# A change to a kernel

A Trainium2 kernel in raw Bass. Each change is traced through the code before it is run; then its result is given, and at the end why.

## The inputs

From the reference program:

~~~python
D_MODEL = 1024
BATCH = 1
SEQ = 256
DEPTH = 2
D_MIX = D_MODEL
D_FF = 2816
NORM_EPS = 1e-6
CONV_W = 4
A_WIDTH = 384
A_HEADS = 6
A_HEAD_DIM = A_WIDTH // A_HEADS
LRU_C = 8.0
B_WIDTH = 384
B_HEADS = 6
B_HEAD_DIM = B_WIDTH // B_HEADS
B_GROUPS = 2
B_STATE = 128
B_CHUNK = 128
B_CONV_DIM = B_WIDTH + 2 * B_GROUPS * B_STATE
B_IN = B_WIDTH + B_CONV_DIM + B_HEADS
C_WIDTH = 256
C_GROUPS = 4
C_GROUP_DIM = C_WIDTH // C_GROUPS
C_CHUNK = 128
IN_COLS = 2 * A_WIDTH + B_IN + 2 * C_WIDTH
DEPTH_2 = 1
SSM_WIDTH = D_MODEL // 2
SSM_GROUP = 16
SSM_GROUPS = SSM_WIDTH // SSM_GROUP
SSM_STATE = 64
DT_MIN = 1e-3
DT_MAX = 1e-1
CONV_CH = D_MODEL // 2
CONV_K = 3
HEAD_DIM = 64
N_HEADS = (D_MODEL // 2) // HEAD_DIM
N_KV_HEADS = 2
GQA = N_HEADS // N_KV_HEADS
ATTN_WIDTH = N_HEADS * HEAD_DIM
KV_WIDTH = N_KV_HEADS * HEAD_DIM
CMP_BLOCK = 32
SEL_BLOCK = 64
N_SELECT = 16
WINDOW = 512
CMP_HIDDEN = 256
Q_CHUNK = 64
FORCE_SCORE = 1e4
NSA_BRANCHES = 3
MIX_BRANCHES = 3
RMS_EPS = 1e-6
def setup_inputs(seed=0):
    out = dict(first_inputs(seed))
    for name, value in second_inputs(seed + 1).items():
        if name != "x":
            out[name + "_2"] = value
    return out
def setup_inputs(seed=0):
    import zlib
    import numpy as np
    out = dict(_drawn_inputs(seed))
    spreads = {}
    factors = {'lru_b_r': 26.412,
     'lru_b_i': 8.0,
     'sgu_ln_g': 3.511,
     'sgu_ln_b': 8.0,
     'mix_norm_g_2': 5.507,
     'ssm_lam_re_2': 200.0,
     'q_norm_g_2': 64.0,
     'k_norm_g_2': 64.0,
     'cmp_pe_2': 49.232,
     'ffn_norm_g_2': 45.578,
     'ssm_lam_im_2': 64.0,
     'ssm_b_re_2': 64.0,
     'ssm_b_im_2': 64.0,
     'ssm_c_re_2': 64.0,
     'ssm_c_im_2': 64.0,
     'ssm_d_2': 4.507,
     'ssm_log_dt_2': 64.0,
     'ssm_w_glu_2': 3.823,
     'cmp_w1_2': 4.454,
     'cmp_w2_2': 4.01}
    for name, (base, spread) in spreads.items():
        noise = np.random.default_rng([zlib.crc32(name.encode()), seed]).standard_normal(out[name].shape)
        drawn = base * np.exp(spread * noise) if base else spread * noise
        out[name] = jnp.asarray(drawn.astype(out[name].dtype))
    for name, factor in factors.items():
        out[name] = (out[name] * factor).astype(out[name].dtype)
    return out
~~~

## The kernel

This version passes the check below. Parts that the changes do not touch are left out, as marked.

~~~python
import concourse.bass as bass
from concourse import mybir
from concourse.alu_op_type import AluOpType as ALU
from contextlib import ExitStack
F32 = mybir.dt.float32
F32R = mybir.dt.float32r
ACT = mybir.ActivationFunctionType
AX = mybir.AxisListType
P = 128
S = 256
T = S // P
D = 1024
KD = D // P
FF = 2816
FT = FF // P
CH = 1024
# ... lines 17 to 19 left out
LAYERS = 2
AW, BW, CW = 384, 384, 256
AB = AW // P
XB = 7
# ... lines 24 to 29 stand in the diff
MIX2_CHUNKS = 90
PAIRS = 4
HEAD_ORDER = [4 * (i % 2) + i // 2 for i in range(2 * PAIRS)]
HELD = 4
BODY = FT - HELD
MIX2_BASE = LAYERS * LAYER_CHUNKS
FFN3_BASE = MIX2_BASE + MIX2_CHUNKS
TOTAL = FFN3_BASE + FFN_CHUNKS
FFN_BASES = [0, FFN_CHUNKS + MIX_CHUNKS]
MIX_BASE = FFN_CHUNKS
C_ZDT, C_XBC, C_REC, C_GATE, C_PAD, C_UV, C_OUT = 0, 4, 11, 14, 17, 18, 22
# ... lines 41 to 43 left out
OUT_ORDER = [0, 1, 2, 3, 4, 5, 6, 7]
D_Q, D_KVC, D_NG, D_U, D_KV, D_U3, D_MIXED = 0, 4, 8, 9, 12, 16, 17
W1_CHUNK = [D_MIXED + c for c in (0, 1, 3, 4, 6, 7, 9, 10)]
EARLY = [(i, b) for i in range(KD) for b in range(3)][:18]
# ... lines 48 to 54 stand in the diff
CHANNEL_CHUNK += [D_ROUNDS + c for c in range(20, 26)]
D_CONV, E_CHUNK = CHANNEL_CHUNK[:12], CHANNEL_CHUNK[12:]
D_B = [D_ROUNDS + c for c in (3, 8, 13, 18)]
SPLIT_AFTER = {0: [6], 1: [7], 2: [8], 3: [9, 10], 4: [11], 5: [12], 6: [13], 7: [14, 15], 8: [16], 9: [17],
               10: [18], 11: [19, 20], 12: [21], 13: [22], 14: [23], 15: [24, 25]}
SPLIT_AFTER = {r: [D_ROUNDS + c for c in cs] for r, cs in SPLIT_AFTER.items()}
LATE = {}
# ... lines 62 to 64 left out
D_PAD = D_ROUNDS + 26 + len(LATE)
D_OUT = D_PAD + 1
TWO_PI_EXACT = 6.283185307179586
TWO_PI = 6.283185
# ... lines 69 to 71 left out
    at, out = 0, {}
# ... lines 73 to 81 left out
PN, NPN = columns(("cw", 12), ("ssm_d", 4), ("lre", 16), ("lim", 16), ("ldt", 16), ("c", 1024), ("q_g", HD),
# ... lines 83 to 88 left out
    def inc(self, ins):
        ins.then_inc(self.sem, 1)
        self.k += 1
    def wait(self, eng, k):
        eng.wait_ge(self.sem, self.base + k)
    def end(self, name=""):
        assert self.k == self.per, (name, self.k, self.per)
class Place:
    def __init__(self, rounds, base, widths=None):
        self.rounds, self.base, self.widths = rounds, base, widths or {}
    def slot(self, c):
        return (self.base + c) % RING
    def count(self, c):
        return self.rounds * RING + (self.base + c + 1)
    def loaded(self, c):
        return (self.rounds + ((self.base + c) // RING + 1)) * 16
    def later(self, rounds):
        return Place(self.rounds + rounds, self.base, self.widths)
# ... lines 107 to 111 left out
JOB = {name: k + 1 for k, name in enumerate(JOBS)}
BANK = {name: k % 4 for k, name in enumerate(BANKED)}
BY_DVE = ["cs", "xtok0", "xtok1"] + [f"csb{h}" for h in range(HEADS)] + ["sgu0", "sgu1"]
# ... lines 115 to 121 stand in the diff
BANK2.update((name, 4 + k % 4) for k, name in enumerate(CHANNELS[:AHEAD]))
# ... lines 123 to 129 stand in the diff
    _turn = [f"pt{_r - 1}"] if _r else []
    _new = [f"sc{_r}", f"bu{_r}"]
    _channel = [CHANNELS[AHEAD + _r]]
    _cmp = [["pct"], ["co0", "co1"]] if _r == 0 else [[], []]
    BANKED2 += _new + _cmp[0] + _turn + _channel + _cmp[1]
    BANK2.update(zip(_new + (_cmp[0] + _turn), [SCORES, INPUTS, TURNED]))
    BANK2.update(zip(_channel + _cmp[1], [SPARE if _r % 2 else CHANNEL, SPARE, TURNED]))
    BY_ACT2 += _turn + _new[:1] + _cmp[0] + (_channel if AHEAD + _r >= 12 or (AHEAD + _r) % 3 == 0 else []) + _cmp[1]
    BY_DVE2 += ([f"bu{_r + 1}"] if _r + 1 < ROUNDS else []) + (_channel if AHEAD + _r < 12 and (AHEAD + _r) % 3 else [])
    JOBS2 += (_new if _r % 4 != 3 else _new[:1]) + _cmp[0] + _turn + _cmp[1] + ([f"pv{_r - 2}"] if _r >= 2 else []) + ([f"y5{_r - 1}"] if _r and _r % 2 == 0 else [])
# ... lines 140 to 154 left out
JOB2 = {name: k + 1 for k, name in enumerate(JOBS2)}
def block_program(nc, stream, x_in, pf_a, pf_b, pm, pm2, out, spilled):
    ctx = ExitStack()
    with ctx:
# ... lines 159 to 176 left out
        par = sb("par", [P, NPM])
        ident = sb("ident", [P, P])
# ... lines 179 to 188 left out
        small = sb("small", [P, 2])
        scope = ExitStack()
        def m1(name, shape, dt=F32):
            return scope.enter_context(nc.sbuf_tensor(name, shape, dt))
# ... lines 193 to 231 left out
        qT = m1("qT", [P, PAIRS, S])
        kT = m1("kT", [P, 2, 2, S])
        xchi, xclo = m1("xchi", [P, 2, 16, 16], F32R), m1("xclo", [P, 2, 16, 16], F32R)
        otok = m1("otok", [P, T, 512])
# ... lines 236 to 239 left out
        cc, cvt = m1("cc", [P, S]), m1("cvt", [P, S])
        sm = m1("sm", [P, 2, 2, S])
        pT = m1("pT", [P, 2, 512])
        pcT = m1("pcT", [P, T, P])
        pc = m1("pc", [P, T, 8, 16])
# ... lines 245 to 251 stand in the diff
        tokens_f = m1("tokens_f", [P, S])
        identr, maskr = m1("identr", [P, P], F32R), m1("maskr", [P, P], F32R)
        mask8 = m1("mask8", [P, 8])
        cmask = m1("cmask", [P, T, 2, 8])
        ngate = m1("ngate", [P, T * 24])
        s5p = m1("s5p", [P, 8, 16])
# ... lines 258 to 260 left out
        magic = m1("magic", [P, 2])
# ... lines 262 to 267 left out
        minus_cre = par[:, NPN + 4 * S:NPN + 6 * S]
# ... lines 269 to 362 left out
        job2, evac2, vec2 = one("job"), one("evac"), one("vec")
# ... lines 364 to 369 left out
        turns_stored, turns_loaded = sem("turns_stored"), [sem(f"turns_loaded{i}") for i in range(2)]
# ... lines 371 to 384 left out
        def split_lo(dve, place, cs):
            for c in cs:
                cols = used(place, c)
                dve.wait_ge(hi_ready, place.count(c))
                nc.vector.tensor_tensor(chunk(wlo, place, c)[:, cols], chunk(raw, place, c)[:, cols], chunk(whi, place, c)[:, cols].bitcast(F32),
                                        ALU.subtract).then_inc(lo_ready, 1)
# ... lines 391 to 397 left out
        def product(o, lhi, llo, rhi, rlo, start, stop):
            return [nc.tensor.matmul(o, lhi, rhi, start=start, stop=False),
                    nc.tensor.matmul(o, lhi, rlo, start=False, stop=False),
                    nc.tensor.matmul(o, llo, rhi, start=False, stop=stop)]
        def bc(ap, n):
            return ap.unsqueeze(2).broadcast_to([P, ap.shape[1], n])
# ... lines 404 to 439 left out
        def low(dve, q, g, granules):
            for i in granules:
                dve.wait_ge(xhi_ready, q * 8 + (i + 1))
                for a in range(2):
                    bank, t, k = granule(i, a)
                    ins = nc.vector.scalar_tensor_tensor(out=xlo[:, k, t * P:(t + 1) * P], in0=bank, scalar=g[:, k:k + 1],
# ... lines 446 to 568 left out
        def held(pe, at, cs, left, ready, turns):
            last = len(cs) - 1
            order = [(n, h) for n in range(last - 1) for h in range(2)] + [(n, h) for h in range(2) for n in (last - 1, last)]
            for t in range(T):
                for n, h in order:
# ... lines 574 to 577 left out
                    hi, lo = chunk(whi, at, c), chunk(wlo, at, c)
# ... lines 579 to 597 left out
        def ffn_pe(pe, n, q, place, turns):
            def head(t):
                hi, lo = [chunk(w, place, 0, 4).rearrange("p (c k n) -> p c k n", c=4, k=KD) for w in (whi, wlo)]
# ... lines 601 to 621 left out
            def columns_of(at, c, o):
                pe.wait_ge(lo_ready, at.count(c))
                hi, lo = chunk(whi, at, c), chunk(wlo, at, c)
# ... lines 625 to 634 left out
            def down(at, j, c, hidden):
                pe.wait_ge(lo_ready, at.count(c))
                pe.wait_ge(hlo_ready, hidden)
                hi, lo = chunk(whi, at, c), chunk(wlo, at, c)
# ... lines 639 to 644 left out
            def first_down(at, c, hidden):
                pe.wait_ge(lo_ready, at.count(c))
                pe.wait_ge(hlo_ready, hidden)
                hi, lo = chunk(whi, at, c), chunk(wlo, at, c)
# ... lines 649 to 684 left out
        def ffn_act(act, n, q, place, following, beside=None):
            def head(t):
                act.wait_ge(rstd_ready, q * T + (t + 1))
                nc.scalar.activation(sg[:, t, :].rearrange("p (j n) -> p j n", j=2), pairs(W[t][:, :])[:, :, 0, :], ACT.Silu,
                                     scale=xrstd[:, t:t + 1]).then_inc(sg_ready, 1)
# ... lines 690 to 792 left out
        def mix_pe(pe, q, r, place, turns):
            def done(name, ins):
                job.inc(ins)
                assert job.k == JOB[name], name
            def channels(name, c):
                begin(pe, BANKED, name)
                pe.wait_ge(lo_ready, place.count(c))
                hi, lo = chunk(whi, place, c), chunk(wlo, place, c)
                for k in range(KD):
                    m = product(bank(name, slice(0, S)), hi[:, k * P:(k + 1) * P], lo[:, k * P:(k + 1) * P],
                                xhi[:, k, :], xlo[:, k, :], k == 0, k == KD - 1)
                m[-1].then_inc(consumed, 1)
            def tokens(name, t, c, n, at=0, first=False, padded=False, last=False):
                chunks = -(-KD * n // CH)
                hi, lo = chunk(whi, place, c, chunks), chunk(wlo, place, c, chunks)
                recent = []
                for k in range(KD):
                    if k == 0 or ((k + 1) * n - 1) // CH > (k * n - 1) // CH:
                        pe.wait_ge(lo_ready, place.count(c + ((k + 1) * n - 1) // CH))
                    if first:
                        split_wait(pe, q, t, k)
                        if (t, k) == (0, KD - 1):
                            turn_scaled(pe, q, r, 1)
                    recent += product(bank(name, slice(at, at + n)), xhi[:, k, t * P:(t + 1) * P], xlo[:, k, t * P:(t + 1) * P],
                                      hi[:, k * n:(k + 1) * n], lo[:, k * n:(k + 1) * n], k == 0, k == KD - 1)
                    if padded and k == 0:
                        recent[0].then_inc(consumed, 1)
                    if last:
                        release(recent[-3:], used_up(k, n))
                return recent[-1]
# ... lines 823 to 899 left out
            def left(k, t):
                hi, lo = (yahi, yalo) if k < AB else (yhi, ylo)
# ... lines 902 to 904 left out
            for i, k in enumerate(OUT_ORDER[:-HELD]):
# ... lines 906 to 911 left out
                hi, lo = chunk(whi, place, C_OUT + i), chunk(wlo, place, C_OUT + i)
# ... lines 913 to 921 left out
        def mix_act(act, place):
            def emptied(name, ins):
                evac.inc(ins)
                assert BY_ACT[evac.k - 1] == name, name
# ... lines 926 to 1020 left out
        def mix_dve(dve, place):
            def step(ins):
                vstep.inc(ins)
                vstep.wait(dve, vstep.k)
            def conv(out_, bank_, w, b, done):
                step(nc.vector.tensor_scalar(out_, bank_, w[:, 3:4], b, ALU.mult, ALU.add))
                for late in range(1, 4):
                    ins = nc.vector.scalar_tensor_tensor(out=out_[:, late:], in0=bank_[:, 0:S - late], scalar=w[:, 3 - late:4 - late], in1=out_[:, late:],
# ... lines 1029 to 1035 left out
            def emptied(name, ins):
                vec.inc(ins)
                assert BY_DVE[vec.k - 1] == name, name
# ... lines 1039 to 1067 left out
            for t in range(T):
                ins = nc.vector.scalar_tensor_tensor(out=ad[:, t, :], in0=sp_[:, t * HEADS:(t + 1) * HEADS], scalar=-1.0, in1=ea[:, :], op0=ALU.mult, op1=ALU.mult)
# ... lines 1070 to 1118 left out
            for t in range(T):
                evac.wait(dve, BY_ACT.index(f"uv{t}") + 1)
# ... lines 1121 to 1148 left out
        def bank2(name, cols=slice(0, 512)):
            b = BANK2[name]
            return (W[b] if b < SPARE else [acc[:, 1, 512:D], acc[:, 0, 0:512], acc[:, 0, 512:D], acc[:, 1, 0:512]][b - SPARE])[:, cols]
        def begin2(pe, name):
            i = BANKED2.index(name)
            before = [other for other in BANKED2[:i] if BANK2[other] == BANK2[name]][-1:]
            if before:
                before = before[0]
                if before in BY_ACT2:
                    evac2.wait(pe, BY_ACT2.index(before) + 1)
                else:
                    vec2.wait(pe, BY_DVE2.index(before) + 1)
        def nkeys(t):
            return (t + 1) * P
        def mix2_pe(pe, q, r, place, turns):
# ... lines 1164 to 1175 stand in the diff
                chunks = -(-KD * n // CH)
                hi, lo = chunk(whi, place, c, chunks), chunk(wlo, place, c, chunks)
                recent = []
                for k in range(KD):
                    if k == 0 or ((k + 1) * n - 1) // CH > (k * n - 1) // CH:
                        pe.wait_ge(lo_ready, place.count(c + ((k + 1) * n - 1) // CH))
                    if first:
                        split_wait(pe, q, t, k)
                        if (t, k) == (0, KD - 1):
                            turn_scaled(pe, q, r, 1)
                    recent += product(bank2(name, slice(at, at + n)), xhi[:, k, t * P:(t + 1) * P], xlo[:, k, t * P:(t + 1) * P],
                                      hi[:, k * n:(k + 1) * n], lo[:, k * n:(k + 1) * n], k == 0, k == KD - 1)
                    if last:
                        release(recent[-3:], used_up(k, n))
                return recent[-1]
# ... lines 1191 to 1193 left out
            begin2(pe, "q0")
            done("q0", tokens("q0", 0, D_Q, 512, first=True))
            begin2(pe, "q1")
# ... lines 1197 to 1207 stand in the diff
            tokens("kv1", 1, D_KV, 512, last=True)
            channels("u3", D_U3)
            def channel(*at):
                for i in at:
                    channels(CHANNELS[i], CHANNEL_CHUNK[i])
            def compress(w, half):
                if half == 0:
                    begin2(pe, f"hid{w}")
# ... lines 1216 to 1227 left out
            for w in range(2):
                begin2(pe, f"hidt{w}")
                evac2.wait(pe, BY_ACT2.index(f"hid{w}") + 1)
# ... lines 1231 to 1234 left out
            for w in range(2):
                begin2(pe, f"cmp{w}")
                evac2.wait(pe, BY_ACT2.index(f"hidt{w}") + 1)
# ... lines 1238 to 1261 left out
            evac2.wait(pe, BY_ACT2.index("kct") + 1)
# ... lines 1263 to 1270 left out
            wc_ready.wait(pe, 1)
# ... lines 1272 to 1291 left out
            def states_out(pair):
                rot_ready.wait(pe, 2 * pair + 2)
# ... lines 1294 to 1296 left out
                for i in range(4):
                    for r in (2 * pair, 2 * pair + 1):
                        cre, cim = [par[:, PN["c"]][:, (2 * r + j) * 32:(2 * r + j + 1) * 32] for j in range(2)]
# ... lines 1300 to 1303 left out
            def turn(r):
                t = r % 2
                begin2(pe, f"pt{r}")
                evac2.wait(pe, BY_ACT2.index(f"sc{r}") + 1)
# ... lines 1308 to 1317 left out
            def compressed_values(t):
                begin2(pe, f"co{t}")
                evac2.wait(pe, BY_ACT2.index("pct") + 1)
                vec2.wait(pe, BY_DVE2.index("cmp1") + 1)
                done(f"co{t}", nc.tensor.matmul(bank2(f"co{t}"), pcT[:, t, :], vcs.rearrange("p h n -> p (h n)"), start=True, stop=True))
            def values(r):
                h, t = r // 2, r % 2
                evac2.wait(pe, BY_ACT2.index(f"pt{r}") + 1)
# ... lines 1326 to 1363 left out
            for i in range(KD):
# ... lines 1365 to 1367 left out
                for name, c, left, right in ((f"lin{i}", LATE[f"lin{i}"], (y5hi, y5lo), (y5hi, y5lo)), (f"br{i}", LATE[f"br{i}"], (cvhi, cvlo), (ohi, olo))):
                    begin2(pe, name)
                    pe.wait_ge(lo_ready, place.count(c))
                    if i == 0:
                        y5_split.wait(pe, 2)
                        cv_split.wait(pe, 4)
                        vec2.wait(pe, BY_DVE2.index("ot3") + 1)
# ... lines 1375 to 1380 left out
            for k in range(KD - HELD):
# ... lines 1382 to 1384 left out
                hi, lo = chunk(whi, place, c), chunk(wlo, place, c)
                for t in range(T):
                    for h in range(2):
                        cols = slice(h * 512, (h + 1) * 512)
                        ms = product(acc[:, t, cols], mxhi[:, k, t * P:(t + 1) * P], mxlo[:, k, t * P:(t + 1) * P],
                                     hi[:, cols], lo[:, cols], k == 0, False)
                        if k == 0 and t == 0 and h == 0:
                            ms[0].then_inc(consumed, 1)
                ms[-1].then_inc(consumed, 1)
# ... lines 1394 to 1458 stand in the diff
                for part in TWO_PI_PARTS:
# ... lines 1460 to 1521 stand in the diff
                assert BY_ACT2[evac2.k - 1] == name, (name, BY_ACT2[evac2.k - 1])
            def projected(c):
                act.wait_ge(consumed, place.count(c) + RING)
            def copy(name, o, i):
                emptied(name, nc.scalar.activation(o, i, ACT.Copy))
            split_hi(act, place, [4, 5])
            def load_turns(g):
                rot_ready.wait(act, 2 * g - 2)
                act.dma_start(table[g % 2].rearrange("p a b n -> p (a b n)"), spilled[g - KEPT_TURNS]).then_inc(turns_loaded[g % 2], 16)
            job2.wait(act, JOB2["q0"])
            copy("q0", xn[:, 0, 0:512], bank2("q0"))
            split_hi(act, place, range(6, 9))
            projected(D_Q + 3)
            copy("q1", xn[:, 1, 0:512], bank2("q1"))
            split_hi(act, place, [9])
            for i in range(4):
                w, h = i // 2, i % 2
                projected(D_KVC + i)
                for p in range(2):
                    rows = slice(p * HD, (p + 1) * HD)
                    src = bank2(f"kvc{i}", slice(0, S))[rows].rearrange("d (b j p) -> d j b p", b=8, p=2)[:, :, :, p]
                    ins = nc.scalar.activation(xc[rows, w, :, h * 8:h * 8 + 8], src, ACT.Copy)
# ... lines 1544 to 1554 stand in the diff
            act.wait_ge(consts2, 9)
            inputs(2)
            for w in range(2):
                xc32.wait(act, w + 1)
                xcs.inc(nc.scalar.activation(xchi[:, w], xc[:, w], ACT.Copy))
            masks.inc(nc.scalar.activation(identr[:, :], ident[:, :], ACT.Copy))
            masks.inc(nc.scalar.activation(maskr[:, :], y5t[:, 0:P], ACT.Copy))
            job2.wait(act, JOB2["kv0"])
            copy("kv0", xn[:, 0, 512:], bank2("kv0"))
            split_hi(act, place, range(18, 21))
            projected(D_KV + 3)
            copy("kv1", xn[:, 1, 512:], bank2("kv1"))
# ... lines 1567 to 1570 left out
            evac2.wait(act, evac2.k)
# ... lines 1572 to 1588 left out
            def conv_high(j):
                vec2.wait(act, BY_DVE2.index(f"cv{3 * j + 2}") + 1)
# ... lines 1591 to 1598 left out
            for w in range(2):
                job2.wait(act, JOB2[f"hidt{w}"])
# ... lines 1601 to 1607 left out
            job2.wait(act, JOB2["cmp0"])
            copy("cmp0", kcn[0:16, 0, :], bank2("cmp0", slice(0, HD))[0:16])
            ahead(5)
            for t in range(T):
                job2.wait(act, JOB2[f"qt{t}"])
                copy(f"qt{t}", qT[:, :, t * P:(t + 1) * P], bank2(f"qt{t}").rearrange("p (a n) -> p a n", a=PAIRS))
            for t in range(T):
                job2.wait(act, JOB2[f"kt{t}"])
# ... lines 1616 to 1621 left out
            job2.wait(act, JOB2["kct"])
# ... lines 1623 to 1632 left out
            def turned_back(p):
                job2.wait(act, JOB2[f"pt{p}"])
                if p >= 2:
                    job2.wait(act, JOB2[f"pv{p - 2}"])
# ... lines 1637 to 1646 left out
            for r in range(ROUNDS):
# ... lines 1648 to 1651 left out
                for b in range(2):
                    ins = nc.scalar.activation(sm[:, t, b, 0:nkeys(t)], bank2(f"sc{r}", slice(b * S, b * S + nkeys(t))), ACT.Exp,
                                               bias=nm[:, t, b:b + 1], accum_out=rs[:, r // 4 % 2, h % 2, t, b:b + 1])
                emptied(f"sc{r}", ins)
                if r == 0:
                    job2.wait(act, JOB2["pct"])
# ... lines 1658 to 1664 left out
                if r == 0:
                    for i in range(T):
                        job2.wait(act, JOB2[f"co{i}"])
# ... lines 1668 to 1677 left out
            for b in range(4):
                job2.wait(act, JOB2[f"ot{b}"])
# ... lines 1680 to 1704 left out
            split_hi(act, place, range(D_PAD + 6, MIX2_CHUNKS + 2))
        def mix2_pool(pool):
            def mean_pow(out_, in_, n):
                nrm.inc(nc.gpsimd.tensor_tensor(out_, in_, halves[:, 0:T * n].rearrange("p (t n) -> p t n", t=T), ALU.pow))
            means, rstds = [v[:, :].rearrange("p (t n) -> p t n", t=T) for v in (qk_ms, qk_rstd)]
            s5m.wait(pool, 1)
# ... lines 1711 to 1719 stand in the diff
                if r >= 2:
                    job2.wait(pool, JOB2[f"y5{r // 2 * 2 - 1}"])
                tt(rotated[:, r % 2, 1, :, :], g2[:, :, :], sinr, ALU.mult)
                rot_ready.inc(tt(rotated[:, r % 2, 0, :, :], g2[:, :, :], cosr, ALU.mult))
        def mix2_dve(dve, place):
            def step(ins):
                vstep2.inc(ins)
                vstep2.wait(dve, vstep2.k)
            def emptied(name, ins):
                vec2.inc(ins)
                assert BY_DVE2[vec2.k - 1] == name, (name, BY_DVE2[vec2.k - 1])
            tt, ts, stt = nc.vector.tensor_tensor, nc.vector.tensor_scalar, nc.vector.scalar_tensor_tensor
            split_lo(dve, place, [4, 5])
            split_lo(dve, place, range(6, 10))
            def conv(i):
                j = i // 3
                if i % 3 == 1:
                    dve.wait_ge(consumed, place.count(D_CONV[i]) + RING)
                    evac2.wait(dve, BY_ACT2.index(f"cv{i - 1}") + 1)
# ... lines 1739 to 1757 left out
            for t in range(T):
                evac2.wait(dve, BY_ACT2.index(f"q{t}") + 1)
# ... lines 1760 to 1771 left out
            for w in range(2):
                evac2.wait(dve, BY_ACT2.index(f"kvc{2 * w + 1}") + 1)
# ... lines 1774 to 1779 left out
            evac2.wait(dve, BY_ACT2.index("kv0") + 1)
            squared(0, slice(512, 768), 4, 8)
            split_lo(dve, place, range(18, 21))
            evac2.wait(dve, BY_ACT2.index("kv1") + 1)
# ... lines 1784 to 1806 left out
            evac2.wait(dve, BY_ACT2.index("cmp0") + 1)
# ... lines 1808 to 1810 left out
            job2.wait(dve, JOB2["cmp1"])
# ... lines 1812 to 1821 left out
            for t in range(T):
                job2.wait(dve, JOB2[f"cs{t}"])
# ... lines 1824 to 1842 left out
            def s5_sum(k):
                job2.wait(dve, JOB2[f"y5{4 * k + 3}"])
# ... lines 1845 to 1849 left out
            def combine(j):
                job2.wait(dve, JOB2[f"pv{4 * j + 3}"])
                evac2.wait(dve, BY_ACT2.index(f"sc{4 * j + 3}") + 1)
                scale = rs[:, j % 2, :, :, :]
# ... lines 1854 to 1861 left out
                if j == 0:
                    evac2.wait(dve, BY_ACT2.index("co1") + 1)
# ... lines 1864 to 1868 left out
            def front(r):
                h, t = r // 2, r % 2
                nk = nkeys(t)
                job2.wait(dve, JOB2[f"sc{r}"])
                if r >= 2:
                    evac2.wait(dve, BY_ACT2.index(f"sc{r - 2}") + 1)
                smax.inc(nc.vector.tensor_reduce(nm[:, t, :], bank2(f"sc{r}").rearrange("p (b n) -> p b n", b=2)[:, :, 0:nk], AX.X, ALU.max, negate=True))
                if h < KEPT_TURNS:
                    tab.wait(dve, 32)
# ... lines 1878 to 1882 left out
                else:
                    job2.wait(dve, JOB2[f"bu{r}"])
                b3 = bank2(f"bu{r}").rearrange("p (b n) -> p b n", b=2)
# ... lines 1886 to 1888 left out
            for r in range(ROUNDS):
                vec2.wait(dve, BY_DVE2.index(f"bu{r}") + 1)
# ... lines 1891 to 1923 left out
            for i in range(KD):
# ... lines 1925 to 1930 left out
                if late:
                    evac2.wait(dve, BY_ACT2.index(f"g{i}2") + 1)
# ... lines 1933 to 1945 left out
            split_lo(dve, place, range(D_PAD + 6, MIX2_CHUNKS + 2))
        def mixround(n):
            return mixsigs["job"].round + n
        def layer_places(l):
            r = l * (LAYER_CHUNKS // RING)
            return Place(r, FFN_BASES[0]), Place(r, MIX_BASE, {C_ZDT + 3: KD * ZDT - 3 * CH, C_PAD: 2}), Place(r, FFN_BASES[1])
# ... lines 1952 to 1958 stand in the diff
            rows = x_in.rearrange("(t p) d -> p t d", p=P)
            for c in range(RING):
                if c % 4 == 0:
                    sp.dma_start(x[:, c // 4, :], rows[:, c // 4, :]).then_inc(x_loaded[c // 4], 16)
                sp.dma_start(chunk(raw, Place(0, 0), c), stream[c]).then_inc(arrived[c], 16)
            with sp.Fori(1, TOTAL // RING) as i:
                for c in range(RING):
                    sp.wait_ge(lo_ready, i * RING + (c - RING + 1))
                    sp.dma_start(chunk(raw, Place(0, 0), c), stream[i * RING + c]).then_inc(arrived[c], 16)
            assert TOTAL % RING == 0
            for t in range(T):
                for h in range(2):
                    sp.wait_ge(x_ready, 2 * T * 7 + 2 * t + h + 1)
                    sp.dma_start(out[t * P:(t + 1) * P, halves_of(h)], x[:, t, halves_of(h)]).then_inc(out_stored, 16)
            sp.wait_ge(out_stored, 2 * T * 16)
        @block.gpsimd
        def _(pool):
            nc.gpsimd.memset(ident[:, :], 0.0).then_inc(pads, 1)
# ... lines 1977 to 1980 left out
            nc.gpsimd.affine_select(out=ident[:, :], in_=ident[:, :], compare_op=ALU.not_equal, fill=1.0, base=0, pattern=[[-1, P]], channel_multiplier=1).then_inc(consts, 1)
            nc.gpsimd.affine_select(out=upper[:, :], in_=upper[:, :], compare_op=ALU.is_ge, fill=0.0, base=0, pattern=[[1, S]], channel_multiplier=-1).then_inc(consts, 1)
            nc.gpsimd.affine_select(out=maskadd[:, :], in_=maskadd[:, :], compare_op=ALU.is_ge, fill=NEG, base=0, pattern=[[1, S]], channel_multiplier=-1).then_inc(consts, 1)
            nc.gpsimd.memset(small[:, 0:1], -0.5).then_inc(consts, 1)
            nc.gpsimd.memset(small[:, 1:2], EPS).then_inc(consts, 1)
# ... lines 1986 to 2033 left out
        def _(act):
# ... lines 2035 to 2046 left out
            for l in range(LAYERS):
# ... lines 2048 to 2060 left out
                if l == LAYERS - 1:
                    act.dma_start(par[:, 0:NPN], pm2).then_inc(par_loaded, 16)
# ... lines 2063 to 2138 left out
def region(w):
    import numpy as np
    k, n = w.shape
    flat = w.reshape(k // P, P, n).transpose(1, 0, 2).reshape(P, -1)
    chunks = -(-flat.shape[1] // CH)
    flat = np.concatenate([flat, np.zeros((P, chunks * CH - flat.shape[1]), w.dtype)], axis=1)
# ... lines 2145 to 2181 left out
def mix2_chunks(a):
# ... lines 2183 to 2185 left out
    u, c_b, c_c, c_x, q, kc, vc, ks, vs, kw, vw, ng, mg = np.split(w, cut, axis=1)
    q = q.reshape(D, 2 * PAIRS, HD)[:, HEAD_ORDER].reshape(D, -1)
    ng = ng.reshape(D, 2 * PAIRS, 3)[:, HEAD_ORDER].reshape(D, -1)
# ... lines 2189 to 2228 left out
def kernel(**inputs):
# ... lines 2230 to 2254 left out
    spilled = nc.dram_tensor("spilled", (len(TURN_ORDER) - KEPT_TURNS, P, 4 * S), F32).ap()
# ... lines 2256 to 2258 left out
~~~

## The check

Each version is built for the chip and then run in the instruction-level simulator with its race detector on. The run must end, and the outputs must be finite and agree with the reference within bounds. A version can fail by a data race, a semaphore race, a deadlock, NaN or inf, wrong values, a read of memory that it has not written, or a refusal by the build. The simulator fills memory that was never written with NaN and refuses most reads of bytes that still belong to an earlier tile.

## Change 1, to the kernel above

~~~diff
--- before.py
+++ after.py
@@ -24,6 +24,7 @@
 HEADS = 6
 HD = 64
 VSTEPS = 49
+NG = 24
 FFN_CHUNKS = 3 * FT
 MIX_CHUNKS = 30
 LAYER_CHUNKS = 2 * FFN_CHUNKS + MIX_CHUNKS
@@ -48,7 +49,6 @@
 D_ROUNDS = D_MIXED + 16
 TURN_ORDER = [2, 3, 4, 5, 6, 7, 0, 1]
 KEPT_TURNS = 2
-FIRST_TURN, TURN_STEP = 5, 4
 CHANNELS = [f"cv{s}" for s in range(12)] + [f"e{j}" for j in range(len(EARLY))]
 AHEAD = 8
 CHANNEL_CHUNK = [D_MIXED + c for c in (2, 5, 8, 11, 12, 13, 14, 15)] + [D_ROUNDS + c for c in (0, 1, 2, 4, 5, 6, 7, 9, 10, 11, 12, 14, 15, 16, 17, 19)]
@@ -115,7 +115,7 @@
 BY_ACT = [name for name in BANKED[:BANKED.index("sgu0")] if name not in BY_DVE and name[:3] not in ("rec", "xbc")]
 Y_ORDER = ["ya", "ybt0", "ybt1", "ybt2", "yct0", "yct1"]
 ROUNDS = 16
-BANKED2 = (["q0", "q1"] + [f"kvc{i}" for i in range(4)] + ["ng", "u0", "u1", "u2", "kv0", "kv1", "u3", "hid0", "cv0", "cv1", "hid1", "cv2",
+BANKED2 = (["q0", "q1"] + [f"kvc{i}" for i in range(4)] + ["ng", "u0", "ngt", "u1", "u2", "kv0", "kv1", "u3", "hid0", "cv0", "cv1", "hid1", "cv2",
            "cv3", "hidt0", "hidt1", "cv4", "cmp0", "cmp1", "cv5", "qt0", "qt1", "kt0", "kt1", "cv6", "kct", "cs0", "cv7", "cs1"])
 _turns = [name for name in BANKED2 if name not in CHANNELS]
 BANK2 = {name: k % 4 for k, name in enumerate(_turns)}
@@ -123,7 +123,7 @@
 BY_DVE2 = ["cv1", "cv2", "cmp1", "cv4", "cv5", "cs0", "cs1", "cv7", "bu0"]
 BY_ACT2 = BANKED2[:BANKED2.index("hid0")] + ["cv0", "hid0", "hid1"]
 BY_ACT2 += [name for name in BANKED2[BANKED2.index("cv3"):] if name not in BY_DVE2]
-JOBS2 = ["q0", "kv0"] + [name for name in BANKED2[BANKED2.index("hidt0"):] if name not in CHANNELS]
+JOBS2 = ["q0", "ngt", "kv0"] + [name for name in BANKED2[BANKED2.index("hidt0"):] if name not in CHANNELS]
 SCORES, INPUTS, TURNED, CHANNEL = [(len(_turns) + k) % 4 for k in range(4)]
 SPARE = 4
 for _r in range(ROUNDS):
@@ -245,7 +245,6 @@
         ce = m1("ce", [P, T, 8, 8])
         cst = m1("cst", [P, 8])
         table = [m1("table", [P, 2, 2, S]), par[:, NPN:NPN + 4 * S].rearrange("p (a b n) -> p a b n", a=2, b=2)]
-        frac = m1("frac", [P, 2, 2, S])
         v2, g2 = m1("v2", [P, 2, S]), m1("g2", [P, 2, S])
         rotated = m1("rotated", [P, 2, 2, 2, S])
         y5t = m1("y5t", [P, S])
@@ -1164,12 +1163,12 @@
             def done(name, ins):
                 job2.inc(ins)
                 assert JOBS2[job2.k - 1] == name, (name, JOBS2[job2.k - 1])
-            def channels(name, c):
+            def channels(name, c, n=P):
                 begin2(pe, name)
                 pe.wait_ge(lo_ready, place.count(c))
                 hi, lo = chunk(whi, place, c), chunk(wlo, place, c)
                 for k in range(KD):
-                    m = product(bank2(name, slice(0, S)), hi[:, k * P:(k + 1) * P], lo[:, k * P:(k + 1) * P],
+                    m = product(bank2(name, slice(0, S))[0:n], hi[:, k * n:(k + 1) * n], lo[:, k * n:(k + 1) * n],
                                 xhi[:, k, :], xlo[:, k, :], k == 0, k == KD - 1)
                 m[-1].then_inc(consumed, 1)
             def tokens(name, t, c, n, at=0, first=False, last=False):
@@ -1197,11 +1196,15 @@
             tokens("q1", 1, D_Q, 512, first=True, last=True)
             for i in range(4):
                 channels(f"kvc{i}", D_KVC + i)
-            begin2(pe, "ng")
-            tokens("ng", 0, D_NG, 24)
-            tokens("ng", 1, D_NG, 24, at=24, last=True)
+            channels("ng", D_NG, NG)
             for b in range(3):
                 channels(f"u{b}", D_U + b)
+                if b == 0:
+                    begin2(pe, "ngt")
+                    evac2.wait(pe, BY_ACT2.index("ng") + 1)
+                    for t in range(T):
+                        m = nc.tensor.transpose(bank2("ngt", slice(t * NG, (t + 1) * NG)), cc[0:NG, t * P:(t + 1) * P], ident[0:NG, 0:NG])
+                    done("ngt", m)
             begin2(pe, "kv0")
             done("kv0", tokens("kv0", 0, D_KV, 512))
             begin2(pe, "kv1")
@@ -1394,65 +1397,67 @@
             held(pe, place, [D_OUT + KD - HELD + n for n in range(HELD)],
                  lambda n, t: (mxhi[:, KD - HELD + n, t * P:(t + 1) * P], mxlo[:, KD - HELD + n, t * P:(t + 1) * P]),
                  lambda n: mix_lo.wait(pe, KD - HELD + n + 1), turns)
+        def turn_buffer(k):
+            return (sm[:, :, :, :], pT[:, :, :].rearrange("p a (b n) -> p a b n", b=2), otok[:, :, :].rearrange("p a (b n) -> p a b n", b=2), qT[:, :, :].rearrange("p (a b) n -> p a b n", a=2))[k]
+        def turn_stage(k, i):
+            return rotated[:, i] if k < 3 else table[i]
+        def turn_counts(act, n):
+            part, g = turn_buffer(n // 2)[:, n % 2], TURN_ORDER[n]
+            for i in range(2):
+                tab_k.inc(nc.scalar.activation(part[:, i, :], tokens_f[:, :], ACT.Identity, scale=s5p[:, 2, 2 * g + i:2 * g + i + 1], bias=magic[:, 0:1]))
+            tab_k.wait(act, 4 * n + 2)
+            for i in range(2):
+                tab_k.inc(nc.scalar.activation(part[:, i, :], part[:, i, :], ACT.Identity, bias=magic[:, 1:2]))
+        def turn_sines(act, k):
+            if 0 < k < 3:
+                act.wait_ge(turns_stored, 32 * k)
+            frac_ready.wait(act, 2 * k + 2)
+            for scale, part in ((TWO_PI, 1), (TWO_PI / 2, 0)):
+                for i in range(2):
+                    tab.inc(nc.scalar.activation(turn_stage(k, i)[:, :, part, :], turn_buffer(k)[:, i], ACT.Sin, scale=scale))
+        def turn_cosines(act, k):
+            tab.wait(act, 8 * k + 4)
+            for i in range(2):
+                o = turn_stage(k, i)[:, :, 0, :]
+                tab.inc(nc.scalar.activation(o, o, ACT.Square))
+            tab.wait(act, 8 * k + 6)
+            for i in range(2):
+                o = turn_stage(k, i)[:, :, 0, :]
+                tab.inc(nc.scalar.activation(o, o, ACT.Identity, scale=-2.0, bias=1.0))
         def turns_act(act, j):
-            k, at = divmod(j - FIRST_TURN, TURN_STEP)
-            pair = [2 * k, 2 * k + 1]
             if j == 2:
                 act.wait_ge(par_loaded, 3 * 16)
                 s5a.inc(nc.scalar.activation(s5p[:, 0, :], par[:, PN["ldt"]], ACT.Exp))
-            elif j == 3:
-                s5v.wait(act, 2)
+            elif j == 4:
                 s5a.inc(nc.scalar.activation(s5p[:, 3, :], s5p[:, 1, :], ACT.Exp))
-            elif j == 4:
-                s5v.wait(act, 3)
+            elif j == 6:
                 s5a.inc(nc.scalar.activation(s5p[:, 4, :], s5p[:, 2, :], ACT.Sin, scale=TWO_PI))
                 s5a.inc(nc.scalar.activation(s5p[:, 5, :], s5p[:, 2, :], ACT.Sin, scale=TWO_PI / 2))
+            if j == 3:
+                s5v.wait(act, 3)
                 act.wait_ge(tokens_ready, 1)
-            elif k < 4 and at == 0:
-                if k:
-                    tab.wait(act, 8 * k - 4)
-                for n in pair:
-                    g = TURN_ORDER[n]
-                    for i in range(2):
-                        tab_k.inc(nc.scalar.activation(frac[:, n % 2, i, :], tokens_f[:, :], ACT.Identity, scale=s5p[:, 2, 2 * g + i:2 * g + i + 1], bias=magic[:, 0:1]))
-                tab_k.wait(act, 8 * k + 4)
-                for n in pair:
-                    for i in range(2):
-                        tab_k.inc(nc.scalar.activation(frac[:, n % 2, i, :], frac[:, n % 2, i, :], ACT.Identity, bias=magic[:, 1:2]))
-            elif k < 4 and at == 2:
-                if k == 0:
-                    wc_ready.wait(act, 1)
-                else:
-                    act.wait_ge(turns_stored, 32 * k)
-                frac_ready.wait(act, 2 * k + 2)
-                for scale, part in ((TWO_PI, 1), (TWO_PI / 2, 0)):
-                    for n in pair:
-                        tab.inc(nc.scalar.activation(table[n % 2][:, :, part, :], frac[:, n % 2], ACT.Sin, scale=scale))
-            elif k < 4 and at == 3:
-                tab.wait(act, 8 * k + 4)
-                for n in pair:
-                    o = table[n % 2][:, :, 0, :]
-                    tab.inc(nc.scalar.activation(o, o, ACT.Square))
-                tab.wait(act, 8 * k + 6)
-                for n in pair:
-                    o = table[n % 2][:, :, 0, :]
-                    tab.inc(nc.scalar.activation(o, o, ACT.Identity, scale=-2.0, bias=1.0))
+            if j % 2 == 1 and j < 19:
+                turn_counts(act, (j - 3) // 2)
+            elif j in (8, 12, 16, 20):
+                turn_sines(act, (j - 8) // 4)
+            elif j in (10, 14, 18):
+                k = (j - 10) // 4
+                turn_cosines(act, k)
                 tab.wait(act, 8 * k + 8)
-                for n in pair:
-                    if TURN_ORDER[n] >= KEPT_TURNS:
-                        act.dma_start(spilled[TURN_ORDER[n] - KEPT_TURNS], table[n % 2].rearrange("p a b n -> p (a b n)")).then_inc(turns_stored, 16)
+                for i in range(2):
+                    act.dma_start(spilled[TURN_ORDER[2 * k + i] - KEPT_TURNS], turn_stage(k, i).rearrange("p a b n -> p (a b n)")).then_inc(turns_stored, 16)
         def turns_dve(dve, j):
             def step(ins):
                 vstep2.inc(ins)
                 vstep2.wait(dve, vstep2.k)
             tt, ts, stt = nc.vector.tensor_tensor, nc.vector.tensor_scalar, nc.vector.scalar_tensor_tensor
             sp = lambda i: s5p[:, i, :]
-            k, at = divmod(j - FIRST_TURN, TURN_STEP)
+            lre, lim = par[:, PN["lre"]], par[:, PN["lim"]]
             if j == 2:
                 dve.wait_ge(par_loaded, 3 * 16)
                 s5a.wait(dve, 1)
-                s5v.inc(tt(sp(6), par[:, PN["lim"]], sp(0), ALU.mult))
-                s5v.inc(tt(sp(1), par[:, PN["lre"]], sp(0), ALU.mult))
+                s5v.inc(tt(sp(6), lim, sp(0), ALU.mult))
+                s5v.inc(tt(sp(1), lre, sp(0), ALU.mult))
                 s5v.wait(dve, 2)
                 step(ts(sp(7), sp(6), 1.0 / TWO_PI_EXACT, MAGIC, ALU.mult, ALU.add))
                 step(ts(sp(7), sp(7), MAGIC, None, ALU.subtract))
@@ -1460,62 +1465,50 @@
                     step(stt(out=sp(6), in0=sp(7), scalar=-part, in1=sp(6), op0=ALU.mult, op1=ALU.add))
                 step(ts(sp(2), sp(6), 1.0 / TWO_PI_EXACT, 0.5, ALU.mult, ALU.min))
                 s5v.inc(ts(sp(2), sp(2), -0.5, None, ALU.max))
-            elif j == 5:
+            elif j % 2 == 0 and j < 20:
+                n = (j - 4) // 2
+                part, g = turn_buffer(n // 2)[:, n % 2], TURN_ORDER[n]
+                tab_k.wait(dve, 4 * n + 4)
+                for i in range(2):
+                    vstep2.inc(stt(out=part[:, i, :], in0=tokens_f[:, :], scalar=s5p[:, 2, 2 * g + i:2 * g + i + 1], in1=part[:, i, :], op0=ALU.mult, op1=ALU.subtract))
+            elif 5 <= j < 20:
+                n = (j - 5) // 2
+                part = turn_buffer(n // 2)[:, n % 2]
+                vstep2.wait(dve, vstep2.k)
+                frac_ready.inc(ts(part, part, 0.5, -0.5, ALU.min, ALU.max))
+            if j == 9:
                 s5a.wait(dve, 4)
                 step(tt(sp(5), sp(5), sp(5), ALU.mult))
                 step(ts(sp(5), sp(5), -2.0, 1.0, ALU.mult, ALU.add))
                 step(tt(sp(5), sp(5), sp(3), ALU.mult))
+            elif j == 11:
                 step(ts(sp(5), sp(5), 1.0, None, ALU.subtract))
                 step(tt(sp(4), sp(4), sp(3), ALU.mult))
-                step(tt(sp(6), par[:, PN["lre"]], par[:, PN["lre"]], ALU.mult))
-                step(tt(sp(7), par[:, PN["lim"]], par[:, PN["lim"]], ALU.mult))
+                step(tt(sp(6), lre, lre, ALU.mult))
+            elif j == 13:
+                step(tt(sp(7), lim, lim, ALU.mult))
                 step(tt(sp(6), sp(6), sp(7), ALU.add))
                 step(nc.vector.reciprocal(sp(6), sp(6)))
-                step(tt(sp(7), sp(5), par[:, PN["lre"]], ALU.mult))
-                step(tt(sp(0), sp(4), par[:, PN["lim"]], ALU.mult))
+            elif j == 15:
+                step(tt(sp(7), sp(5), lre, ALU.mult))
+                step(tt(sp(0), sp(4), lim, ALU.mult))
                 step(tt(sp(7), sp(7), sp(0), ALU.add))
+            elif j == 17:
                 step(tt(sp(7), sp(7), sp(6), ALU.mult))
-                step(tt(sp(0), sp(4), par[:, PN["lre"]], ALU.mult))
-                step(tt(sp(1), sp(5), par[:, PN["lim"]], ALU.mult))
+                step(tt(sp(0), sp(4), lre, ALU.mult))
+                step(tt(sp(1), sp(5), lim, ALU.mult))
+            elif j == 19:
                 step(tt(sp(0), sp(0), sp(1), ALU.subtract))
                 step(tt(sp(0), sp(0), sp(6), ALU.mult))
                 step(ts(sp(5), sp(0), -1.0, None, ALU.mult))
                 coef_ready.inc(ts(sp(1), sp(7), -1.0, None, ALU.mult))
-            elif k < 4 and at == 1:
-                tab_k.wait(dve, 8 * k + 8)
-                for n in (2 * k, 2 * k + 1):
-                    g = TURN_ORDER[n]
-                    for i in range(2):
-                        ins = stt(out=frac[:, n % 2, i, :], in0=tokens_f[:, :], scalar=s5p[:, 2, 2 * g + i:2 * g + i + 1], in1=frac[:, n % 2, i, :], op0=ALU.mult, op1=ALU.subtract)
-                        vstep2.inc(ins)
-                vstep2.wait(dve, vstep2.k)
-                for n in range(2):
-                    frac_ready.inc(ts(frac[:, n], frac[:, n], 0.5, -0.5, ALU.min, ALU.max))
         def turns_pool(pool):
-            ints = frac[:, 0, 0, :].bitcast(mybir.dt.int32)
+            ints = qT[:, 0, :].bitcast(mybir.dt.int32)
             nc.gpsimd.iota(ints, pattern=[[1, S]], base=0, channel_multiplier=0).then_inc(pads, 1)
             nc.gpsimd.memset(magic[:, 0:1], MAGIC).then_inc(pads, 1)
             nc.gpsimd.memset(magic[:, 1:2], -MAGIC).then_inc(pads, 1)
             pool.wait_ge(pads, 7)
             nc.gpsimd.tensor_copy(tokens_f[:, :], ints).then_inc(tokens_ready, 1)
-            coef_ready.wait(pool, 1)
-            def step(ins):
-                pool_step.inc(ins)
-                pool_step.wait(pool, pool_step.k)
-            c4 = par[:, PN["c"]].rearrange("p (r i n) -> p r i n", r=16, i=2)
-            cre, cim = c4[:, :, 0, :], c4[:, :, 1, :]
-            flat = par[:, NPN:NPN + 6 * S]
-            a3, b3, d3 = [flat[:, i * 512:(i + 1) * 512].rearrange("p (r n) -> p r n", r=16) for i in range(3)]
-            tt = nc.gpsimd.tensor_tensor
-            step(tt(a3, cre, bc(s5p[:, 7, :], 32), ALU.mult))
-            step(tt(b3, cim, bc(s5p[:, 5, :], 32), ALU.mult))
-            step(tt(a3, a3, b3, ALU.add))
-            step(tt(b3, cre, bc(s5p[:, 5, :], 32), ALU.mult))
-            step(tt(d3, cim, bc(s5p[:, 1, :], 32), ALU.mult))
-            step(tt(cim, b3, d3, ALU.add))
-            step(tt(d3, a3, small[:, 0:1].unsqueeze(2).broadcast_to([P, 16, 32]), ALU.mult))
-            step(tt(d3, d3, d3, ALU.add))
-            wc_ready.inc(nc.gpsimd.tensor_copy(cre, a3))
         def mix2_act(act, place):
             def emptied(name, ins):
                 evac2.inc(ins)
@@ -1544,11 +1537,14 @@
                 emptied(f"kvc{i}", ins)
                 split_hi(act, place, [10 + i])
             projected(D_NG)
-            emptied("ng", nc.scalar.activation(ngate[:, :], bank2("ng", slice(0, 48)), ACT.Sigmoid))
+            emptied("ng", nc.scalar.activation(cc[0:NG, :], bank2("ng", slice(0, S))[0:NG], ACT.Sigmoid))
             split_hi(act, place, [14])
             def inputs(b):
                 projected(D_U + b)
                 copy(f"u{b}", uT[:, b, :], bank2(f"u{b}", slice(0, S)))
+                if b == 0:
+                    job2.wait(act, JOB2["ngt"])
+                    copy("ngt", ngate[:, :], bank2("ngt", slice(0, T * NG)))
                 split_hi(act, place, [15 + b])
             inputs(0)
             inputs(1)
@@ -1711,9 +1707,27 @@
             mean_pow(rstds[:, :, 0:8], means[:, :, 0:8], 8)
             s5m.wait(pool, 2)
             mean_pow(rstds[:, :, 8:12], means[:, :, 8:12], 4)
+            pool.wait_ge(turns_stored, 96)
+            def step(ins):
+                pool_step.inc(ins)
+                pool_step.wait(pool, pool_step.k)
+            c4 = par[:, PN["c"]].rearrange("p (r i n) -> p r i n", r=16, i=2)
+            cre, cim = c4[:, :, 0, :], c4[:, :, 1, :]
+            d3 = minus_cre.rearrange("p (r n) -> p r n", r=16)
+            a3, b3 = [rotated[:, 0, i].rearrange("p a n -> p (a n)").rearrange("p (r n) -> p r n", r=16) for i in range(2)]
+            tt = nc.gpsimd.tensor_tensor
+            coef_ready.wait(pool, 1)
+            step(tt(a3, cre, bc(s5p[:, 7, :], 32), ALU.mult))
+            step(tt(b3, cim, bc(s5p[:, 5, :], 32), ALU.mult))
+            step(tt(a3, a3, b3, ALU.add))
+            step(tt(b3, cre, bc(s5p[:, 5, :], 32), ALU.mult))
+            step(tt(d3, cim, bc(s5p[:, 1, :], 32), ALU.mult))
+            step(tt(cim, b3, d3, ALU.add))
+            step(tt(d3, a3, small[:, 0:1].unsqueeze(2).broadcast_to([P, 16, 32]), ALU.mult))
+            step(tt(d3, d3, d3, ALU.add))
+            wc_ready.inc(nc.gpsimd.tensor_copy(cre, a3))
             s5m.wait(pool, 3)
             nrm.inc(nc.gpsimd.tensor_tensor(kc_st[0:16, 1:2], kc_st[0:16, 0:1], halves[0:16, 0:1], ALU.pow))
-            tt = nc.gpsimd.tensor_tensor
             for r in range(ROUNDS):
                 cosr, sinr = [table[r // 2 % 2][:, r % 2, i, :].unsqueeze(1).broadcast_to([P, 2, S]) for i in range(2)]
                 scanned.wait(pool, 2 * r + 2)
@@ -1952,7 +1966,7 @@
         def begin_mix(signals, l):
             for s in signals:
                 s.begin(l)
-        mix2_place, last_place = Place(0, MIX2_BASE, {D_PAD: 2}), Place(0, FFN3_BASE)
+        mix2_place, last_place = Place(0, MIX2_BASE, {D_NG: KD * NG, D_PAD: 2}), Place(0, FFN3_BASE)
         weights_a, weights_b = pfa[:, PF["pre_g"]], pfb[:, PF["pre_g"]]
         @block.sync
         def _(sp):
~~~

### Trace

1. The hunks in order.
 - `NG = 24` is added. `FIRST_TURN, TURN_STEP` are dropped.
 - `BANKED2` and `JOBS2` gain "ngt".
 - Buffer `frac` is removed.
 - `channels` in the second mixer takes a width `n`. "ng" becomes a channel product, and "ngt" transposes it from `cc`.
 - `turns_act` is rewritten around `turn_buffer` (`sm`, `pT`, `otok`, `qT`), `turn_stage` (`rotated`, then `table`), `turn_counts`, `turn_sines` and `turn_cosines`. Semaphores: `tab_k`, `frac_ready`, `tab`, `turns_stored`.
 - `turns_dve` spreads its steps over `j`.
 - `turns_pool` keeps only the iota part. The coefficient products move to `mix2_pool`, with scratch in `rotated[:, 0]`.
 - `mix2_act` evacuates "ng" into `cc[0:NG]` and "ngt" into `ngate`.
 - `mix2_place` gets width `D_NG: KD * NG`.

2. Order of "ngt". PE issues ng, u0, ngt, u1. `BY_ACT2` is the prefix of `BANKED2`: ng, u0, ngt, u1. ACT emits ng, then in `inputs(0)` u0, then `job2.wait(act, JOB2["ngt"])` and ngt. Is there a cycle? PE's ngt waits for ACT's ng, which waits only for `projected(D_NG)`, one increment of `consumed` from the ng product. u0's product is issued before ngt, so ACT's u0 does not need ngt. `JOBS2` is q0, ngt, kv0, and the `done` calls come in that order. No cycle.

3. Shapes of "ng". lhsT is `hi[:, k*24:(k+1)*24]`, the moving operand is `xhi[:, k, :]` of 256, and the output is `[0:24]` by 256, one bank. The chunk's used columns are 8*24 = 192, which equals the new width. The transposes read `cc[0:24, 128 columns]` with a 24x24 identity and write columns 0:24 and 24:48. The `ngate` copy reads `T * NG` = 48 columns, all written. The sigmoid is elementwise, so moving it before the transpose keeps its value. The transposes wait on `evac2` for ng. Closed.

4. Banks. `_turns` grows by one, and `BANK2`, `SCORES`, `INPUTS`, `TURNED`, `CHANNEL` all derive from its length. `begin2` derives the previous user from `BANKED2`, so the rotation stays guarded.

5. Range of `j`. Could `turns_act` meet j = 1 and give n = -1? The old code at j = 1 would have had k = -1, at = 0 and waited and computed on pair [-2, -1], so the passing calls start at 2. The old last action was k = 3, at = 3, that is j = 20, so calls reach 20.

6. Counts. `turn_counts` runs at j = 3, 5, ..., 17, for n = 0..7. Each n gives 4 increments of `tab_k`, with a wait at 4n + 2 between the two halves. For n = 0 the waits are 2 (ACT) and 4 (DVE at j = 4). For n = 7 they are 30 and 32 (DVE at j = 18). DVE clamps at j = 5..19 odd, one `frac_ready` each: 8 in all. `turn_sines` waits 2k + 2: k = 0 at j = 8 needs 2 (given at j = 5, 7), and k = 3 at j = 20 needs 8 (given by j = 19). These agree.

7. Coefficient setup. `s5v.wait(act, 3)` stands at j = 3, before the j = 4 and j = 6 activations, and `s5v` reaches 3 at DVE's j = 2. `s5a` gets 1 at j = 2, 1 at j = 4 and 2 at j = 6, so `s5a.wait(dve, 4)` at j = 9 is met. The iota lands in `qT[:, 0, :]`. ACT first writes `qT` at n = 6, after `tokens_ready`. Closed.

8. Reuse of `rotated`. Rounds k = 0, 1, 2 stage there, each stored by two DMAs of 16. k = 1 waits for 32 and k = 2 for 64. Pool waits `turns_stored, 96`, the full sum of six DMAs, before writing `a3, b3` in `rotated[:, 0]`. The Trainium skill's DMA page says that the full increment means all data has landed. As 96 is the full total, no partial fill can meet it.

9. Sines and cosines. Each `turn_sines` gives 4 `tab` increments: two scales times two i. Each `turn_cosines` gives 4: two Square, two Identity. The calls are:
 - `elif j in (8, 12, 16, 20): turn_sines(act, (j - 8) // 4)`, k = 0, 1, 2, 3.
 - `elif j in (10, 14, 18): k = (j - 10) // 4; turn_cosines(act, k)`, k = 0, 1, 2.

 Values: after j = 8, 4; after j = 10, 8; j = 12, 12; j = 14, 16; j = 16, 20; j = 18, 24; j = 20, 28. The waits 8k+4, 8k+6 and 8k+8 are met for k = 0, 1, 2, the last being 24.

10. Does anything run the cosines for k = 3? `turn_cosines` is a name new in this diff, so lines outside the diff cannot call it. The added lines call it only in the branch above. The added lines of `mix2_act` touch only cc, ngate and ngt. The old body gave 8 per k over four values of k, so all 32 came from it, and the removed block took the last four along.

11. Who waits for them? `front(r)` in `mix2_dve` keeps `if h < KEPT_TURNS: tab.wait(dve, 32)`. With `KEPT_TURNS = 2`, h = 0 meets it at r = 0. `tab` stops at 28, so the Vector queue stops there. Pool then waits on `scanned` and never gives `rot_ready`, and the output DMA's `x_ready` never reaches its count. Even without the wait, `table[i][:, :, 0, :]` would hold a half-angle sine instead of a cosine.

12. Could a count check at build time fire first? `end` asserts `k == per`, but whether it is called for `tab` stands in left-out lines, so the verdict rests on the printed wait.

13. Ranking. The missing increments are certain on every schedule and are met in the second mixer's first round. Nothing earlier was found to race or read unwritten bytes. The forecast is a hang at `tab.wait(dve, 32)` with the count at 28.

Verdict before the run: it deadlocks (chance of passing: 3 in 100).

### Result

The version deadlocked.

~~~text
DeadlockException: Deadlock detected!
simulate(): machine quiescent with 14 timeline(s) still parked — deadlock:
  The program has branches, so an instruction said to be still to come may never run.
  Core 0: DVE is stuck at I-5291 (EventSemaphore, just before kernel.py:1900): n_tab (Sem199) is 28 and must be >= 32. Everything found on this core that adds to it has run; ACT I-1909 (Activation, kernel.py:1417) is the last in program order.
  Core 0: PL is stuck at I-334 (TensorTensor, kernel.py:1736): n_scanned (Sem209) is 0 and must be >= 2. DVE I-5299 (TensorScalarPtr, kernel.py:1910) would add 1, but comes 5 instructions after I-5291, where DVE is stuck; 31 more instructions would add to it.
  Core 0: ACT is stuck at I-2170 (Activation, kernel.py:1519): n_job (Sem180) is 20 and must be >= 22. PE I-11496 (Matmult, kernel.py:400) would add 1, but comes 6 instr
~~~

## Trying a fix

Steps 9 to 11 found this fault. The message's `n_tab`, 28 where at least 32 is needed, is the wait `tab.wait(dve, 32)` in `front(0)`. The Pool line (`n_scanned` 0) and the ACT line (`n_job` 20) describe queues held up behind it.

~~~diff
--- before.py
+++ after.py
@@ -1441,4 +1441,6 @@
             elif j in (8, 12, 16, 20):
                 turn_sines(act, (j - 8) // 4)
+                if j == 20:
+                    turn_cosines(act, 3)
             elif j in (10, 14, 18):
                 k = (j - 10) // 4
~~~

At j = 20 the sines raise `tab` to 28, so the cosine waits at 28 and 30 are met on ACT itself and the four new increments end at 32. Both kept tables then hold cosines, and neither is stored, so `turns_stored` stays at 96. The remaining risk is a later fault in the second mixer, such as the scratch in `rotated` or the new gate transpose, which the deadlock may have hidden. Chance of passing: 83 in 100.

The patched version passed the check.

The run confirms that the fourth cosine round was all that held `tab` short, and that the deadlock hid no later fault that the check can find; it was not a chip run. The patch cures the fault: the four activations also make the cosines that Pool reads. It keeps the whole change and gives up only the space between sines and cosines that k = 0 to 2 have. The start of `mix2_act` would likely serve too.

## Why change 1 failed

A wait above the total of all increments never passes; that rule comes from the code and the message. Before the change the same bound, `k < 4`, stood on the sines and on the cosines, so calls that reached j = 20 gave all four rounds both. A chip would hang too: the Trainium skill's "Debugging Trainium Hangs" lists unsatisfiable semaphore waits as a cause. No chip run is shown.

The trace in hindsight. The forecast was right. Step 9 decided it by listing the calls and reaching 28, step 10 showed that no printed call supplies k = 3, and step 11 tied the shortfall to `tab.wait(dve, 32)`.

Step 5 inferred the range of `j` from the old branches, since the calls stand in left-out lines. The result settles its upper end: a count of 28 needs the four increments of j = 20. Step 12 left open whether a count assertion would refuse the build first; the program was built and simulated, so none fired. Steps 2 to 4 on "ngt" and the banks are supported by the patched version, which adds only the one call under its condition.

To carry over. When a fixed sequence of stages is split into functions called from separate index lists, count the calls of each function for every k, sum their increments, and compare the total with the largest wait on that semaphore on any engine, including waits that the change left alone.
